# A change to a kernel

A Trainium2 kernel in raw Bass. Each change is traced through the code before it is run; then its result is given, and at the end why.

## The inputs

From the reference program:

~~~python
D_MODEL = 1024
BATCH = 1
SEQ = 512
DEPTH = 2
N_MEM = 256
NORM_EPS = 1e-6
A_HEAD_DIM = 64
A_WIDTH = D_MODEL // 2
A_HEADS = A_WIDTH // A_HEAD_DIM
A_DECAY_LORA = 64
A_ICLR_LORA = 64
A_GATE_LORA = 128
A_COLS = 3 * A_WIDTH + A_DECAY_LORA + A_ICLR_LORA + A_GATE_LORA
A_GN_EPS = 64e-5
B_HEAD_DIM = 64
B_WIDTH = D_MODEL // 2
B_HEADS = B_WIDTH // B_HEAD_DIM
B_COLS = 4 * B_WIDTH
RET_CHUNK = 128
ROPE_BASE = 10000.0
HYB_COLS = A_COLS + B_COLS
C_HEAD_DIM = 64
C_V_DIM = 2 * C_HEAD_DIM
C_HEADS = D_MODEL // C_V_DIM
Q_BLOCK = 128
REL_BUCKETS = 32
REL_MAX_DIST = 128
X_HEADS = 4
X_HEAD_DIM = D_MODEL // X_HEADS
D_FF = 4 * D_MODEL
N_EVEN = (DEPTH + 1) // 2
N_ODD = DEPTH // 2
MEM_LEN = 256
EPS = 1e-6
NEG_INF = -1e30
FORCE_SCORE = 1e4
POOL_WIDTH = D_MODEL // 2
POOL_WINDOWS = (2, 4, 8, 16)
POOL_GROUPS = len(POOL_WINDOWS)
POOL_GROUP_DIM = POOL_WIDTH // POOL_GROUPS
DN_WIDTH = D_MODEL - POOL_WIDTH
DN_HEAD_DIM = 128
DN_HEADS = DN_WIDTH // DN_HEAD_DIM
def setup_inputs(seed=0):
    out = dict(first_inputs(seed))
    for name, value in second_inputs(seed + 1).items():
        if name != "x":
            out[name + "_2"] = value
    return out
def setup_inputs(seed=0):
    import zlib
    import numpy as np
    out = dict(_drawn_inputs(seed))
    spreads = {}
    factors = {'mem_norm_w': 8.0,
     'norm_cross_w': 8.0,
     'rwkv_w2': 5.689,
     'rwkv_ln_w': 6.351,
     'rwkv_ln_b': 4.937,
     'ret_ln_w': 5.169,
     'diff_lq1': 5.17,
     'diff_lq2': 8.0,
     'diff_ln_w': 6.114,
     'a_o_norm_2': 3.269,
     'c_ln_2': 3.265,
     'c_pe_k_2': 8.0,
     'c_pe_v_2': 2.906,
     'xa_ln_2': 8.0,
     'xa_mem_ln_2': 6.455}
    for name, (base, spread) in spreads.items():
        noise = np.random.default_rng([zlib.crc32(name.encode()), seed]).standard_normal(out[name].shape)
        drawn = base * np.exp(spread * noise) if base else spread * noise
        out[name] = jnp.asarray(drawn.astype(out[name].dtype))
    for name, factor in factors.items():
        out[name] = (out[name] * factor).astype(out[name].dtype)
    return out
~~~

## The kernel

This version passes the check below. Parts that the changes do not touch are left out, as marked.

~~~python
from contextlib import ExitStack, contextmanager
from functools import partial
import math
import numpy as np
import concourse.bass as bass
from concourse import mybir
F32 = mybir.dt.float32
F32R = mybir.dt.float32r
ACT = mybir.ActivationFunctionType
ALU = mybir.AluOpType
AX = mybir.AxisListType
P = 128
# ... lines 13 to 15 left out
KD = D // P
# ... lines 17 to 74 left out
        for _, _, _, nk, _, _, padded in blocks:
# ... lines 76 to 84 left out
    out, at = {}, 0
# ... lines 86 to 144 left out
        self.sem, self.total, self.base = sem, 0, 0
# ... lines 146 to 148 left out
    def at(self, n):
        return self.base + n
class Core:
# ... lines 152 to 154 left out
        self.where, _ = place_blocks(weight_plan())
# ... lines 156 to 170 left out
        self.before = self.tri[:, 0, :]
# ... lines 172 to 176 left out
        self.lo_made = self.counter("weights_lo_made")
# ... lines 178 to 180 left out
        self.chain, self.block = ExitStack(), None
# ... lines 182 to 186 left out
        at = self.vec_at[name][0] + col
# ... lines 188 to 209 left out
        self.block = self.chain.enter_context(self.nc.Block())
    def close_chain(self):
        self.block = None
# ... lines 213 to 216 left out
    def load_block(self, sp, b, source=None, width=None, at=None):
        if b >= RAW:
            sp.wait_ge(self.lo_made.sem, (b if at is None else at) - RAW + 1)
# ... lines 220 to 234 left out
    def make_lo(self, dve, b, width):
        if b:
            dve.wait_ge(self.lo_made.sem, b)
        dve.wait_ge(self.hi_made.sem, b + 1)
        dve.tensor_tensor(self.wlo[b % SPLIT][:, 0:width], self.raw[b % RAW][:, 0:width],
                          self.whi[b % SPLIT][:, 0:width].bitcast(F32), ALU.subtract) \
           .then_inc(self.lo_made.sem, 1)
# ... lines 242 to 253 left out
def linear(c, name, x_hi, x_lo, n_tok, forms, act_evac=None, dve_evac=None, norm=None, side=None, tables=None, beside=None, start=None):
    blocks = c.where[name]
    shapes, tile = [], 0
    for (b, _, width), form in zip(blocks, forms):
# ... lines 258 to 262 left out
    for _, _, t0, n in shapes:
# ... lines 264 to 279 left out
    with c.stage("linear_tile_taken", "linear_tile_scaled") as (block, taken, scaled):
# ... lines 281 to 286 left out
            def _(sp):
                side.load(sp)
            @block.gpsimd
            def _(pool):
                side.lo_parts(pool)
        @block.sync
        def _(sp):
            if start:
                start.sp(sp)
            if tables:
                tables.issue(sp)
            for i, b in enumerate(blocks):
                c.load_ahead(sp, b[0] + 1 + RAW)
                if beside:
                    beside.sp(sp, i)
        @block.tensor
        def _(pe):
            for i, ((b, _, _), (form, w, t0, n)) in enumerate(zip(blocks, shapes)):
                pe.wait_ge(c.lo_made.sem, b + 1)
# ... lines 306 to 375 left out
        def _(act):
            if start and not late:
                start.act(act)
            work(act, c.make_hi, act_evac, act_side, late and (norm.late_roots, norm.late_row), None, beside and beside.act, start and start.act)
        @block.vector
        def _(dve):
            work(dve, c.make_lo, dve_evac, dve_side, late and (norm.late_sums, lambda dve: None), scale, beside and beside.dve)
# ... lines 383 to 418 left out
class Parts:
    def __init__(self, c, src, weight, hi, lo, name="x"):
        self.c, self.src, self.weight, self.hi, self.lo = c, src, weight, hi, lo
        self.hi_ready, self.lo_ready = c.begin(f"{name}_hi_ready"), c.begin(f"{name}_lo_ready")
# ... lines 423 to 425 left out
    def lo_part(self, dve, k):
# ... lines 427 to 432 left out
        ins.then_inc(self.lo_ready.sem, self.lo_ready.up())
    def wait_hi(self, pe, k):
        pe.wait_ge(self.hi_ready.sem, self.hi_ready.at(k + 1))
    def wait_lo(self, pe, k):
        pe.wait_ge(self.lo_ready.sem, self.lo_ready.at(k + 1))
# ... lines 438 to 466 left out
class Squares:
# ... lines 468 to 471 left out
        self.made, self.added = c.begin("square_ready"), c.begin("square_added")
# ... lines 473 to 476 left out
    def square(self, act, k):
        if k >= 3:
            act.wait_ge(self.added.sem, self.added.at(k - 2))
# ... lines 480 to 483 left out
class Added:
# ... lines 485 to 499 left out
    def act(self, act, i):
        added = self.tiles_taken
        for t in (2 * i, 2 * i + 1):
            if t < Ahead.EARLY:
                act.wait_ge(added.sem, added.at(t + 1))
                self.ahead.hi_part(act, t)
                self.ahead.squares.square(act, t)
class Norm:
# ... lines 508 to 511 left out
        self.n_tok, self.col, self.tiles_taken = n_tok, col, None
# ... lines 513 to 515 left out
        self.landed, self.square, self.added, self.spread, self.normed, self.hi_ready, self.lo_pool, self.lo_dve = \
# ... lines 517 to 534 left out
    def sums(self, pe, added=KD - 1):
        pe.wait_ge(self.added.sem, self.added.at(added))
# ... lines 537 to 544 left out
    def lo_part(self, eng, k, done):
        eng.wait_ge(self.hi_ready.sem, self.hi_ready.at(k + 1))
        eng.tensor_tensor(self.lo[:, k, :], self.buf[:, k, 0:self.n_tok], self.hi[:, k, :].bitcast(F32), ALU.subtract).then_inc(done.sem, done.up())
# ... lines 548 to 580 left out
    def emit(self, block, first=None):
# ... lines 582 to 591 left out
        def _(act):
            c.make_hi(act, first[0], first[2])
            act.wait_ge(c.source.sem, 32)
            for k in range(KD):
                self.parts.hi_part(act, k)
        @block.vector
        def _(dve):
            c.make_lo(dve, first[0], first[2])
            dve.wait_ge(c.source.sem, 32)
            for k in range(KD):
                self.parts.lo_part(dve, k)
            self.opening(dve)
    def emit_parts(self, block, first):
        c, done = self.c, self.ahead.EARLY if self.ahead else 0
        @block.scalar
        def _(act):
            if self.tiles_taken:
                act.wait_ge(self.tiles_taken.sem, self.tiles_taken.at(KD))
            for k in range(done, KD):
                self.parts.hi_part(act, k)
        @block.vector
        def _(dve):
            for k in range(done, KD):
                self.parts.lo_part(dve, k)
    def emit_whole(self, block):
        @block.sync
        def _(sp):
            self.load(sp)
        @block.scalar
        def _(act):
            self.squares(range(KD), act)
            self.roots.root(act)
            if self.hi is not None:
                self.hi_parts(range(KD), act)
        @block.vector
        def _(dve):
            self.add_squares(range(KD), dve)
            self.roots.refine(dve)
            self.apply(range(KD), dve)
        @block.tensor
        def _(pe):
            self.sums(pe)
            self.spread_roots(pe)
        if self.hi is not None:
            @block.gpsimd
            def _(pool):
                self.lo_parts(pool)
class SquaredNorm(Norm):
    def __init__(self, c, ahead, col, row):
        super().__init__(c, c.hT, T, None, ahead.hi, ahead.lo, ahead.squares.room, col, row=row, ahead=ahead)
        self.tiles_taken = c.counter("linear_tile_taken")
    def square_last(self, act):
        act.wait_ge(self.added.sem, self.added.at(0))
        act.activation(self.buf[:, 1, :], self.src[:, KD - 1, :], ACT.Square).then_inc(self.square.sem, self.square.up())
    def add_last(self, dve):
        dve.wait_ge(self.square.sem, self.square.at(1))
        dve.tensor_tensor(self.buf[:, 0, :], self.buf[:, 0, :], self.buf[:, 1, :], ALU.add).then_inc(self.added.sem, self.added.up())
# ... lines 649 to 653 left out
class FinalNorm:
    def __init__(self, c, norm, weight, sum_taken, taken, out):
        self.c, self.norm, self.weight, self.taken, self.out = c, norm, weight, taken, out
        self.sum_taken = lambda k: sum_taken.at(taken + k + 1)
        self.residual = sum_taken
        self.squared, self.added, self.summed, self.spread, self.applied, self.stored = \
# ... lines 660 to 664 left out
    def square(self, act, k):
        act.wait_ge(self.residual.sem, self.sum_taken(k))
        if k >= 3:
            act.wait_ge(self.added.sem, self.added.at(k - 2))
# ... lines 669 to 673 left out
    def finish_pe(self, pe, banks_free):
        c = self.c
        banks_free(pe)
        pe.wait_ge(self.added.sem, self.added.at(KD - 1))
# ... lines 678 to 700 left out
class DoubleNorm(Norm):
# ... lines 702 to 722 left out
    def late_sums(self, dve):
        for i, buf in enumerate((self.buf2, self.buf)):
            for k in range(1, KD):
                dve.wait_ge(self.square.sem, self.square.at(KD * i + k + 1))
                self.c.link(dve, dve.tensor_tensor(buf[:, 0, :], buf[:, 0, :], buf[:, k, :], ALU.add), self.added)
# ... lines 728 to 736 left out
    def late_products(self, pe, t):
        n = self.n_tok // P
        if t == 2:
            pe.wait_ge(self.added.sem, self.added.at(2 * (KD - 1)))
# ... lines 741 to 763 left out
    def emit(self, block, first=None):
        self.parts = Parts(self.c, self.src, None, self.hi, self.lo)
        @block.scalar
        def _(act):
            for k in range(KD):
                self.parts.hi_part(act, k)
        @block.vector
        def _(dve):
            for k in range(KD):
                self.parts.lo_part(dve, k)
HT = T // 2
FIRST, SECOND = slice(0, HT), slice(HT, T)
class MixedTokens:
    def __init__(self, c, x_hi, x_lo, sb, scratch):
        self.c, self.x = c, scratch
        self.t_hi, self.t_lo = ([sb(f"mlp_t_{part}{i}", [P, 4, HT], F32R)[:, :, :] for i in range(3)] for part in ("hi", "lo"))
        self.scaled, self.made, self.hi_ready, self.lo_ready = (c.begin(n) for n in ("scaled", "tokens_mixed", "mixed_hi_ready", "mixed_lo_ready"))
# ... lines 781 to 790 left out
    def mix(self, dve, out, a, b):
        dve.tensor_tensor(out, a, b, ALU.subtract).then_inc(self.made.sem, self.made.up())
    def mix_first(self, dve):
        dve.wait_ge(self.scaled.sem, self.scaled.at(4))
        self.mix(dve, self.t1, self.t3, self.t1)
    def mix_others(self, dve):
        dve.wait_ge(self.scaled.sem, self.scaled.at(8))
        dve.wait_ge(self.made.sem, self.made.at(1))
        self.mix(dve, self.t3, self.t2, self.t3)
        dve.wait_ge(self.made.sem, self.made.at(2))
        self.mix(dve, self.t2, self.t2, self.t1)
        dve.wait_ge(self.made.sem, self.made.at(3))
        self.mix(dve, self.t4, self.t4, self.t2)
# ... lines 804 to 806 left out
    def lo_part(self, dve, n):
        dve.wait_ge(self.hi_ready.sem, self.hi_ready.at(n + 1))
        dve.tensor_tensor(self.parts[n][1], self.kept[n], self.parts[n][0].bitcast(F32), ALU.subtract).then_inc(self.lo_ready.sem, self.lo_ready.up())
def mlp(c, name, following=None, final=None):
    G = FF // 512
    blocks = c.where[name]
    b0, off0, _ = blocks[0]
# ... lines 814 to 820 left out
    SMALL = 5
    with c.memory() as sb:
        x_hi, x_lo = c.ahead.hi, c.ahead.lo
        norm = SquaredNorm(c, c.ahead, sb("norm_col", [P, 5, NT]), sb("norm_row", [P, T])[:, :])
        room = sb("mlp_u", [P, 8, T])
        u = room[:, 0:4, :]
        u_hi, u_lo = ([sb(f"mlp_u_{part}{i}", [P, 4, T], F32R) for i in range(2)] for part in ("hi", "lo"))
        s1 = room[:, 4:8, SECOND]
# ... lines 829 to 831 left out
        with c.stage("relu_ready", "u_ready", "u_hi_ready", "u_lo_ready", "sum_taken", "step_hi_made", "step_lo_made", "weights_mixed",
                     "copied", "products_added") as \
                (block, relu_ready, u_ready, u_hi_ready, u_lo_ready, sum_taken, step_hi, step_lo, weights_mixed, copied, added):
            norm.emit(block)
            mixed = MixedTokens(c, x_hi, x_lo, sb, room)
# ... lines 837 to 845 left out
            raw_quarter = lambda n, i: c.raw[(b0 + n) % RAW][:, BW // 2 * i:BW // 2 * i + BW // 2].rearrange("p (k w) -> p k w", w=HT)
            slot_half = lambda w, s: w[(b0 + steps[s][0]) % SPLIT][:, BW // 2 * steps[s][1]:BW // 2 * steps[s][1] + BW // 2].rearrange("p (k w) -> p k w", w=HT)
            def factors(n):
                a11, a12, a21, a22 = raw_quarter(n, 0), raw_quarter(n, 1), raw_quarter(n + 1, 0), raw_quarter(n + 1, 1)
                return a11, a12, a21, a22, [(a11, 0), (a12, 0), (a11, 3), (a21, 2), (a22, 0), (s1, 1), (a12, 4)]
            def groups(eng, group, counts):
                group(0, lambda f: f(0))
                with eng.Fori(0, (G - 2) // 2) as turn:
                    for g in (1, 2):
                        group(g, lambda f: (f(g + 2) - f(g)) * turn + f(g))
                for signal, n in counts:
                    signal.up(n, G - 1)
            @block.sync
            def _(sp):
                with sp.Fori(0, G - 1) as g:
                    for j in range(4):
                        sp.wait_ge(c.lo_made.sem, 4 * g + (b0 + (1, 2, 4, 4)[j]))
                        sp.dma_start(c.raw[(b0 + j) % RAW][:, :], stream[4 * g + (4 + j), :, :]) \
                          .then_inc(c.landed[(b0 + j) % RAW].sem, 16)
                c.loaded += 4 * (G - 1)
                c.load_ahead(sp, blocks[-1][0] + 1 + RAW)
            def weights_landed(eng, at, n):
                b = b0 + n(1)
                eng.wait_ge(c.landed[b % RAW].sem, at(lambda g: 16 * ((b0 + n(g)) // RAW + 1)))
            @block.scalar
            def _(act):
                def hi_part(at, n):
                    b = b0 + n(1)
                    weights_landed(act, at, n)
                    act.wait_ge(c.tile_done.sem, at(lambda g: c.tiles_end[b0 + n(g) - SPLIT]))
                    act.activation(c.whi[b % SPLIT][:, :], c.raw[b % RAW][:, :], ACT.Copy).then_inc(c.hi_made.sem, 1)
                def step_part(at, s):
                    *_, sources = factors(2)
                    source, mixed_before = sources[s]
                    if s in (0, 1, 4):
                        weights_landed(act, at, lambda g: 4 * g + (3 if s == 4 else 2))
                    else:
                        act.wait_ge(weights_mixed.sem, at(lambda g: weights_mixed.at(4 * g + mixed_before)))
# ... lines 884 to 887 left out
                    act.activation(slot_half(c.whi, s), source, ACT.Copy).then_inc(step_hi.sem if s < SMALL else c.hi_made.sem, 1)
# ... lines 889 to 894 left out
                def group(g, at):
# ... lines 896 to 902 left out
                    if g == 0:
                        act.wait_ge(c.tile_done.sem, tile0 + 4)
                        mixed.hi_part(act, 3)
                    if g:
                        act.wait_ge(added.sem, at(lambda g: added.at(7 * g)))
# ... lines 908 to 922 left out
                c.make_hi(act, b0 + 1, BW)
                mixed.scale(act, range(4), norm.parts.weight)
                norm.roots.root(act)
                mixed.scale(act, range(4, 8), norm.parts.weight)
                mixed.hi_part(act, 0)
                mixed.hi_part(act, 1)
                norm.late_row(act)
                mixed.hi_part(act, 2)
                groups(act, group, [(step_hi, SMALL), (copied, 1)])
                u_ready.up(4, G)
                u_hi_ready.up(4, G)
                c.make_hi(act, b0 + 4 * G - 2, BW)
                c.make_hi(act, b0 + 4 * G - 1, BW)
                for n in range(2):
                    if n == 1 and b0 + 4 * G < len(c.blocks):
                        c.make_hi(act, b0 + 4 * G, c.blocks[b0 + 4 * G][2])
                    if ahead:
                        if n == 0:
                            ahead.wait_combined(act)
                        for k in ((0, 1, 2), (3, 4, 5, 6))[n]:
                            act.wait_ge(sum_taken.sem, sum_taken.at(8 * (G - 1) + k + 1))
                            ahead.hi_part(act, k)
                if ending:
# ... lines 946 to 951 stand in the diff
                    b = b0 + n(1)
# ... lines 953 to 964 stand in the diff
                        dve.wait_ge(step_hi.sem, at(lambda g: step_hi.at(SMALL * g + s + 1)))
                    else:
                        dve.wait_ge(c.hi_made.sem, at(lambda g: b0 + 4 * g + s - 2))
                    dve.tensor_tensor(slot_half(c.wlo, s), sources[s][0], slot_half(c.whi, s).bitcast(F32), ALU.subtract) \
                       .then_inc(step_lo.sem if s < SMALL else c.lo_made.sem, 1)
                def relu_tile(t):
                    dve.wait_ge(c.tile_done.sem, tile0 + t + 1)
                    dve.scalar_tensor_tensor(whole[t][0], c.ps[:, t, :], 0.0, whole[t][1], ALU.max, ALU.mult).then_inc(relu_ready.sem, 1)
                def add(at, n, out, a, b, step, known=0):
                    dve.wait_ge(c.tile_done.sem, at(lambda g: tile0 + ends[4 * g + 1] + step + 1))
                    if known:
                        dve.wait_ge(added.sem, at(lambda g: added.at(7 * g + known)))
                    dve.tensor_tensor(out, a, b, ALU.add).then_inc(added.sem, 1)
                def relu_part(at, p):
                    x, row = pieces[p]
                    dve.wait_ge(added.sem, at(lambda g: added.at(7 * g + (1, 4, 5, 7)[p])))
                    dve.scalar_tensor_tensor(x, x, 0.0, row, ALU.max, ALU.mult).then_inc(relu_ready.sem, 1)
                def u_part(h, at, shift, p):
                    dve.wait_ge(u_hi_ready.sem, at(lambda g: u_hi_ready.at(4 * (g + shift) + p + 1)))
                    x, hi, lo = (pieces[p][0], u_place(u_hi, p, h), u_place(u_lo, p, h)) if shift else (u[:, p, :], u_hi[0][:, p, :], u_lo[0][:, p, :])
                    dve.tensor_tensor(lo, x, hi.bitcast(F32), ALU.subtract).then_inc(u_lo_ready.sem, 1)
                def sum_part(at, t, ends_at):
# ... lines 987 to 1010 stand in the diff
                    step_part(at, 4)
                    if g == 0:
                        for t in range(4):
                            u_part(0, at, 0, t)
                    dve.wait_ge(u_lo_ready.sem, at(lambda g: u_lo_ready.at(4 * g + 4)))
                    dve.wait_ge(copied.sem, at(lambda g: copied.at(g + 1)))
                    add(at, 0, pieces[0][0], first_product[:, :, :], product(1), 1)
                    relu_part(at, 0)
                    if g:
                        dve.wait_ge(added.sem, at(lambda g: added.at(7 * g)))
                    add(at, 1, sums[0], first_product[:, :, :], product(2), 2)
                    step_part(at, 5)
                    if g == 0:
                        dve.wait_ge(mixed.lo_ready.sem, mixed.lo_ready.at(4))
# ... lines 1025 to 1037 left out
                    u_part(g + 1, at, 1, 2)
                    u_part(g + 1, at, 1, 3)
                    for t in range(4):
                        sum_part(at, t, lambda g: ends[4 * g + 3])
                norm.add_last(dve)
                c.make_lo(dve, b0 + 1, BW)
                mixed.mix_first(dve)
                norm.roots.refine(dve)
                mixed.mix_others(dve)
                for n in range(3):
                    mixed.lo_part(dve, n)
                dve.wait_ge(norm.row_ready.sem, norm.row_ready.at(1))
# ... lines 1050 to 1056 stand in the diff
                for t in range(4, 8):
                    sum_part(lambda f: f(G - 1), t, lambda g: ends[4 * g - 1])
                c.make_lo(dve, b0 + 4 * G - 1, BW)
                if ahead:
                    ahead.combine(dve)
                for t in range(8):
                    if t == 4 and b0 + 4 * G < len(c.blocks):
                        c.make_lo(dve, b0 + 4 * G, c.blocks[b0 + 4 * G][2])
                    if ahead and t:
                        ahead.lo_part(dve, t - 1)
                    sum_part(lambda f: f(0), t, lambda g: ends[4 * G - 3])
                    if ending and t >= 2:
# ... lines 1069 to 1073 left out
            def _(pe):
                def weights(at, n, k):
                    b = b0 + n(1)
                    pe.wait_ge(c.lo_made.sem, at(lambda g: b0 + n(g) + 1))
                    return [w[b % SPLIT][:, :].rearrange("p (k w) -> p k w", k=k) for w in (c.whi, c.wlo)]
                def hidden_first():
                    at = lambda f: f(0)
                    for j in range(2):
                        whi, wlo = weights(at, lambda g: j, KD)
                        for i in range(2):
                            t = 2 * j + i
                            cols = slice(P * i, P * i + P)
                            pe.wait_ge(norm.tiles_taken.sem, norm.tiles_taken.at(KD - 3 + t))
# ... lines 1087 to 1096 left out
                def hidden(g, at):
                    for s, (_, _, x) in enumerate(steps):
                        if s < SMALL:
                            pe.wait_ge(step_lo.sem, at(lambda g: step_lo.at(SMALL * g + s + 1)))
                        else:
                            pe.wait_ge(c.lo_made.sem, at(lambda g: b0 + 4 * g + s - 2))
                        if g == 0 and s < 4:
                            pe.wait_ge(relu_ready.sem, relu_ready.at(s + 1))
                        elif s == 0:
                            pe.wait_ge(added.sem, at(lambda g: added.at(7 * g)))
                        elif s == 4:
                            pe.wait_ge(copied.sem, at(lambda g: copied.at(g + 1)))
                        elif s > 4:
                            pe.wait_ge(added.sem, at(lambda g: added.at(7 * g + s - 4)))
                        if g == 0 and x in ("t1", "t2", "t3", "t4"):
                            pe.wait_ge(mixed.lo_ready.sem, mixed.lo_ready.at({"t1": 1, "t3": 2, "t2": 3, "t4": 4}[x]))
                        whi, wlo = slot_half(c.whi, s), slot_half(c.wlo, s)
                        hi, lo = mixed.operands[x]
# ... lines 1115 to 1138 left out
                def group(g, at):
                    hidden(g, at)
                    back(g, at, lambda g: 4 * g + 4, g > 0)
                hidden_first()
                groups(pe, group, [])
                c.tile_done.up(ends[-1])
                back(G - 1, lambda f: f(G - 1), lambda g: 4 * g + 2, True)
                if ending:
                    ending.finish_pe(pe, lambda pe: pe.wait_ge(added.sem, added.at(7 * (G - 1))))
            if ending:
                @block.sync
                def _(sp):
                    ending.finish_sp(sp)
# ... lines 1152 to 1161 left out
class QuarterNorm(Norm):
# ... lines 1163 to 1176 left out
    def open_squares(self):
        self.tile_squared, self.tile_added = self.c.begin("kk_ready"), self.c.begin("kk_summed")
        self.square, self.added = self.tile_squared, self.tile_added
    def start(self):
        super().start()
        self.square, self.added = self.tile_squared, self.tile_added
# ... lines 1183 to 1187 left out
    def act(self, act, i):
        for t in (2 * i, 2 * i + 1):
            act.wait_ge(self.tiles_taken.sem, self.tiles_taken.at(t + 1))
# ... lines 1191 to 1215 left out
    def lo_quarters(self, which, dve):
        for n in which:
            src, hi, lo = self.places[n]
            dve.wait_ge(self.parts_hi.sem, self.parts_hi.at(n + 1))
            dve.tensor_tensor(lo, src, hi.bitcast(F32), ALU.subtract).then_inc(self.parts_lo.sem, self.parts_lo.up())
    def mix(self, dve, out, a, b):
        dve.tensor_tensor(out, a, b, ALU.subtract).then_inc(self.made.sem, self.made.up())
# ... lines 1223 to 1227 left out
    def mix_first(self, dve):
        dve.wait_ge(self.parts_lo.sem, self.parts_lo.at(1))
        dve.wait_ge(self.normed.sem, self.normed.at(8))
        self.mix(dve, self.x11, self.x12, self.x11)
        self.lo_quarters((1, 2), dve)
    def mix_others(self, dve):
        dve.wait_ge(self.made.sem, self.made.at(1))
        self.mix(dve, self.x12, self.x22, self.x12)
        dve.wait_ge(self.parts_lo.sem, self.parts_lo.at(3))
        dve.wait_ge(self.made.sem, self.made.at(2))
        self.mix(dve, self.x22, self.x22, self.x11)
        dve.wait_ge(self.made.sem, self.made.at(3))
        self.mix(dve, self.x21, self.x21, self.x22)
def linear_by_quarters(c, name, quarters, out, tiles_taken, kv_tiles):
# ... lines 1242 to 1249 left out
    s1 = [quarters.x22, quarters.x11]
    first_product, sums = quarters.x12[:, 0:2, :], [quarters.x12[:, 2:4, :], quarters.x21[:, 0:2, :], quarters.x21[:, 2:4, :]]
    with c.stage("step_hi_made", "step_lo_made", "weights_mixed", "copied", "products_added") as (block, step_hi, step_lo, weights_mixed, copied, added):
# ... lines 1253 to 1258 left out
        def factors(n):
            a11, a12, a21, a22 = quarter(tops[n], 0), quarter(tops[n], 1), quarter(tops[n] + 1, 0), quarter(tops[n] + 1, 1)
            return a11, a12, a21, a22, [None, None, (a11, 3), (a21, 2), (a22, 0), (s1[n], 1), (a12, 4)]
# ... lines 1262 to 1264 left out
        def _(sp):
            for n in range(units):
                for b in (tops[n] + RAW, tops[n] + RAW + 1):
                    if b < len(c.blocks):
                        c.load_block(sp, b, at=tops[n] + 1 + RAW)
                        c.loaded += 1
        @block.scalar
        def _(act):
            def step_part(n, s):
                source, mixes = factors(n)[-1][s]
                if mixes:
                    act.wait_ge(weights_mixed.sem, weights_mixed.at(4 * n + mixes))
# ... lines 1277 to 1285 left out
            for n in range(units):
                step_part(n, 2)
                step_part(n, 3)
                if n:
                    act.wait_ge(added.sem, added.at(7 * n))
# ... lines 1291 to 1300 left out
        def _(dve):
            def mix(n, i, out, a, b, op):
                if i:
                    dve.wait_ge(weights_mixed.sem, weights_mixed.at(4 * n + i))
                if i >= 2:
                    dve.wait_ge(c.lo_made.sem, tops[n] + 1)
                dve.tensor_tensor(out, a, b, op).then_inc(weights_mixed.sem, weights_mixed.up())
            def step_part(n, s):
# ... lines 1309 to 1312 left out
                done = step_lo if s < 6 else c.lo_made
                dve.tensor_tensor(half(c.wlo, n, s), factors(n)[-1][s][0], half(c.whi, n, s).bitcast(F32), ALU.subtract) \
                   .then_inc(done.sem, done.up() if s < 6 else 1)
            def add(n, out, a, s, known=0):
                dve.wait_ge(c.tile_done.sem, base + 7 * n + s + 1)
                if known:
                    dve.wait_ge(added.sem, added.at(7 * n + known))
                dve.tensor_tensor(out, a, product(n, s), ALU.add).then_inc(added.sem, added.up())
            def first_mixes(n):
                a11, _, a21, a22, _ = factors(n)
# ... lines 1323 to 1329 left out
            for n in range(units):
                a11, a12, _, _, _ = factors(n)
# ... lines 1332 to 1339 left out
                if n:
                    dve.wait_ge(added.sem, added.at(7 * n))
# ... lines 1342 to 1360 left out
        def _(pe):
            for n in range(units):
                for s, (_, _, x) in enumerate(steps):
                    if s in (0, 1, 6):
                        pe.wait_ge(c.lo_made.sem, tops[n] + (2 if s == 6 else 1))
                    else:
                        pe.wait_ge(step_lo.sem, step_lo.at(4 * n + s - 1))
                    if s == 4:
                        pe.wait_ge(copied.sem, copied.at(n + 1))
                    elif s > 4:
                        pe.wait_ge(added.sem, added.at(7 * n + s - 4))
                    if n == 0 and s < 4:
                        pe.wait_ge(tiles_taken.sem, tiles_taken.at(kv_tiles - 3 + s))
# ... lines 1374 to 1385 left out
def output_and_cross(c, sb, out_name, y, cross):
# ... lines 1387 to 1419 left out
    added = Added(c, c.ahead)
# ... lines 1421 to 1423 left out
        self.norm, self.taken = norm, c.counter("linear_tile_taken")
# ... lines 1425 to 1477 left out
        S = lambda n: c.ps[:, n % 2, :].rearrange("p (i m) -> p i m", m=M)
# ... lines 1479 to 1607 left out
        def _(act):
            for k in range(4) if early else ():
                early.hi_part(act, k)
            for j in range(n):
                if center:
                    act.wait_ge(centered.sem, centered.at(j + 1))
                act.activation(buf[:, j, :], y[:, j, :], ACT.Square).then_inc(square.sem, square.up())
        @block.vector
        def _(dve):
            if center:
                for j in range(n):
                    dve.wait_ge(mean.sem, mean.at(j + 1))
                    dve.scalar_tensor_tensor(y[:, j, :], c.ps[:, 4 + j, :], -1.0 / dim, y[:, j, :], ALU.mult, ALU.add) \
                       .then_inc(centered.sem, centered.up())
            for k in range(4) if early else ():
                early.lo_part(dve, k)
        @block.scalar
        def _(act):
            roots.root(act)
            for k in range(4, KD) if early else ():
                early.hi_part(act, k)
        @block.vector
        def _(dve):
            roots.refine(dve)
            for j in range(n):
                dve.wait_ge(spread.sem, spread.at(j + 1))
                if center:
                    dve.wait_ge(centered.sem, centered.at(j + 1))
                if gain:
                    ins = dve.scalar_tensor_tensor(y[:, j, :], y[:, j, :], gain(j), c.ps[:, 4 + j % 4, :], ALU.mult, ALU.mult)
                else:
                    ins = dve.tensor_tensor(y[:, j, :], y[:, j, :], c.ps[:, 4 + j % 4, :], ALU.mult)
                ins.then_inc(normed.sem, normed.up())
            for j in range(n) if gate is not None else ():
                dve.wait_ge(normed.sem, normed.at(j + 1))
                dve.tensor_tensor(out[:, j, :], y[:, j, :], gate[:, j, :], ALU.mult).then_inc(gated.sem, gated.up())
# ... lines 1644 to 1915 left out
        def _(pe):
            for p in range(NT):
                for j in range(4):
                    mm = pe.transpose(c.ps[:, p, P * j:P * j + P], src[:, j, P * p:P * p + P], c.ident)
                mm.then_inc(turned.sem, turned.up())
        @block.scalar
        def _(act):
            for p in range(NT):
                act.wait_ge(turned.sem, turned.at(p + 1))
                act.activation(dst[:, p, :], c.ps[:, p, :], ACT.Copy).then_inc(taken.sem, taken.up())
def invert(c, W, aT, t, tT, am, x, multiply, mask, units):
# ... lines 1927 to 1932 left out
    with c.stage("am_ready", "init_done", "x_done", "x_taken", "tx_done", "t_ready", "products_done", "masked") as \
            (block, am_ready, init_done, x_done, x_taken, tx_done, t_ready, done, masked):
        @block.gpsimd
        def _(pool):
            for k in range(U + steps):
                b, u = divmod(k, U)
                if b == 0:
                    pool.wait_ge(masked.sem, masked.at(u + 1))
                if 2 <= k < U + 2:
                    pool.wait_ge(t_ready.sem, t_ready.at(2 * (k - 2) + 2))
                elif k >= U + 2:
                    pool.wait_ge(x_done.sem, x_done.at(k - 2 - U + 1))
                pool.tensor_tensor(am[k % 2], aT[u], bc(c.tri[:, 4 + b, :], 1, W), ALU.mult).then_inc(am_ready.sem, am_ready.up())
# ... lines 1946 to 1988 left out
        def _(act):
            for s in range(steps):
                act.wait_ge(x_done.sem, x_done.at(s + 1))
                if s >= 2:
                    act.wait_ge(tx_done.sem, tx_done.at(s - 1))
                act.activation(x[s % 2], c.ps[:, s % 2, 0:CH * W].rearrange("p (i t) -> p i t", t=CH), ACT.Copy) \
                   .then_inc(x_taken.sem, x_taken.up())
        @block.vector
        def _(dve):
            for u in range(U):
                mask(dve, u, done, masked)
            for u in range(U):
                dve.wait_ge(am_ready.sem, am_ready.at(u + 1))
                dve.tensor_tensor(tT[u], bc(c.eye, 1, W), am[u % 2], ALU.subtract).then_inc(t_ready.sem, t_ready.up())
# ... lines 2003 to 2005 left out
            for s in range(steps):
# ... lines 2007 to 2011 left out
                for dst, at, odd in ((t[u], 0, 0), (tT[u], 256, 1)) if b < LEVELS else ((tT[u], 256, 1),):
                    new = c.ps[:, 2 + s % 2, at:at + 32 * W].rearrange("p (i n m) -> p i n m", i=W, m=1 << b)
                    old = part(dst, b, odd)
                    dve.tensor_tensor(old, old, new, ALU.subtract).then_inc(t_ready.sem, t_ready.up())
DECAY = math.exp(-0.5)
class RwkvKeys:
    def __init__(self, c, sb, sh, a, kk, lw, cum, e, f, lora, rest, chunk_decay, mixed, tables):
        self.c, self.sh, self.k, self.gd, self.a, self.kk, self.lw, self.cum, self.e, self.f = c, sh, sh[:, 4:8, :], sh[:, 13, :], a, kk, lw, cum, e, f
        self.lora, self.rest, self.chunk_decay, self.mixed, self.tables = lora, rest, chunk_decay, mixed, tables
# ... lines 2021 to 2057 left out
    def act(self, act, i):
        c, sigmoid, mixed = self.c, self.sigmoid, self.mixed
        if i == 0:
            act.wait_ge(mixed.sem, mixed.at(1))
            act.activation(self.sh[0:64, 12, :], self.sh[0:64, 12, :], ACT.Tanh).then_inc(self.tanh.sem, self.tanh.up())
            act.wait_ge(mixed.sem, mixed.at(2))
            act.activation(self.gd, self.gd, ACT.Sigmoid).then_inc(sigmoid.sem, sigmoid.up())
        elif i in (1, 2):
# ... lines 2066 to 2069 left out
            for j in (2 * i - 2, 2 * i - 1):
                act.wait_ge(mixed.sem, mixed.at(j + 3))
# ... lines 2072 to 2115 left out
def rwkv_mixer(c, y):
    y_a = y[:, 0:4, :]
    with c.memory() as sb:
# ... lines 2119 to 2127 left out
        with c.memory() as sb2:
            x_hi, x_lo = sb2("r_x_hi", [P, KD, T], F32R), sb2("r_x_lo", [P, KD, T], F32R)
            PAD = 2
            pad, stay, rest = sb2("r_pad", [P, PAD, T + 1]), sb2("r_stay", [P, 14]), sb2("r_rest", [P, 4])
            order = [12, 13, *range(4, 12), *range(0, 4)]
            edge_set, mixed = c.begin("edge_set"), c.begin("mixed")
# ... lines 2134 to 2138 left out
            def evac(act, t, psum, done):
                if t == 0:
                    act.wait_ge(edge_set.sem, edge_set.at(3))
                if t >= PAD:
                    act.wait_ge(mixed.sem, mixed.at(t - PAD + 1))
                act.activation(pad[:, t % PAD, 1:T + 1], psum, ACT.Copy)
                act.activation(sh[:, order[t], :], psum, ACT.Copy, scale=stay[:, order[t]:order[t] + 1]).then_inc(done.sem, done.up())
            def shift(dve, t, psum, done):
                dve.wait_ge(done.sem, done.at(t + 1))
                now = sh[:, order[t], :]
                dve.scalar_tensor_tensor(now, pad[:, t % PAD, 0:T], c.v("rwkv_mu", order[t]), now, ALU.mult, ALU.add).then_inc(mixed.sem, mixed.up())
# ... lines 2150 to 2168 left out
            def _(pe):
                for j in range(4):
                    pe.matmul(c.ps[:, 4 + j, :], g2[:, P * j:P * j + P], gd, start=True, stop=True).then_inc(gate_ready.sem, gate_ready.up())
            @block.vector
            def _(dve):
                for k in range(4, KD):
                    early.lo_part(dve, k)
                for j in range(4):
                    dve.tensor_scalar(r[:, j, :], r[:, j, :], c.v("rwkv_ln_w", j), c.v("rwkv_ln_b", j), ALU.mult, ALU.add) \
                       .then_inc(gained.sem, gained.up())
                for j in range(4):
                    dve.wait_ge(gained.sem, gained.at(j + 1))
                    dve.tensor_tensor(r[:, j, :], r[:, j, :], v[:, j, :], ALU.add).then_inc(bonus_added.sem, bonus_added.up())
                for j in range(4):
                    dve.wait_ge(gate_ready.sem, gate_ready.at(j + 1))
                    dve.wait_ge(bonus_added.sem, bonus_added.at(j + 1))
                    dve.tensor_tensor(y_a[:, j, :], c.ps[:, 4 + j, :], r[:, j, :], ALU.mult).then_inc(gated.sem, gated.up())
    return early, GateDone(gated)
def rwkv_tokens(c, keys, r, k, v, tok_a, tok_b, tok_k, tok_v):
    mixed, product = keys.mixed, tok_k
    kk, b_end, k_end = keys.kk, keys.cum, keys.f
    with c.stage("turned", "turned_taken", "bonus_ready", "swapped", "decayed", "bonus_added") as (block, turned, taken, bonus, summed, decayed, bonus_added):
        @block.tensor
        def _(pe):
# ... lines 2193 to 2196 left out
            pe.wait_ge(mixed.sem, mixed.at(10))
# ... lines 2198 to 2216 left out
        def _(act):
            act.wait_ge(mixed.sem, mixed.at(14))
            for n, (dst, bank) in enumerate(((tok_v, 4), (tok_a, 4), (tok_b, 0), (tok_k, 4))):
                if n == 1:
                    act.wait_ge(bonus.sem, bonus.at(4))
                elif n == 3:
                    act.wait_ge(summed.sem, summed.at(4))
                for p in range(NT):
                    act.wait_ge(turned.sem, turned.at(NT * n + p + 1))
                    act.activation(dst[:, p, :], c.ps[:, bank + p, :], ACT.Copy).then_inc(taken.sem, taken.up())
        @block.vector
        def _(dve):
            by_chunk = lambda ap: ap.rearrange("p j (c t) -> p (j c) t", t=CH)
            decays = bc(keys.chunk_decay.rearrange("p j c -> p (j c)"), 2, CH)
            dve.wait_ge(mixed.sem, mixed.at(14))
# ... lines 2232 to 2259 left out
        left, right, _, _ = kinds[n // NT]
        if n >= 2:
            pe.wait_ge(masked.sem, masked.at(n - 1))
        for h, j, rows, _ in heads:
# ... lines 2264 to 2306 left out
        def _(act):
            for p in range(NT):
                act.wait_ge(z_done.sem, z_done.at(p + 1))
                if p >= 2:
                    act.wait_ge(u0_done.sem, u0_done.at(p - 1))
                act.activation(z[p % 2], c.ps[:, p % 2, :], ACT.Copy).then_inc(z_taken.sem, z_taken.up())
                act.wait_ge(w_done.sem, w_done.at(p + 1))
                act.activation(wT[p].rearrange("p j c t -> p c j t"),
                               c.ps[:, 2 + 4 * (p % 2):4 + 4 * (p % 2), 0:4 * CH].rearrange("p c (j t) -> p c j t", t=CH), ACT.Copy).then_inc(w_taken.sem, w_taken.up())
        @block.vector
        def _(dve):
            dve.memset(state[:, 0, :, :], 0.0).then_inc(state_set.sem, state_set.up())
            for p in range(NT):
                dve.wait_ge(u0_done.sem, u0_done.at(p + 1))
                dve.tensor_copy(u0[p], c.ps[:, 4 + p % 2, :]).then_inc(u0_taken.sem, u0_taken.up())
# ... lines 2322 to 2360 left out
        def _(act):
            for n, p, i, half in chunks:
                act.wait_ge(carried_done.sem, carried_done.at(n + 1))
                act.activation(r[:, :, CH * n:CH * n + CH], c.ps[:, 4 + i, 0:4 * CH].rearrange("p (j t) -> p j t", t=CH), ACT.Copy) \
                   .then_inc(carried_taken.sem, carried_taken.up())
# ... lines 2366 to 2403 left out
        c, taken = self.c, self.c.signals["linear_tile_taken"]
# ... lines 2405 to 2524 left out
            def _(pool):
                pool.memset(state[:, :, :, :], 0.0).then_inc(state_set.sem, state_set.up())
            @block.scalar
            def _(act):
                for p in range(NT):
                    act.wait_ge(o_done.sem, o_done.at(p + 1))
                    if p >= 2:
                        act.wait_ge(summed.sem, summed.at(p - 1))
                    act.activation(square[:, p % 2, :], c.ps[:, 4 + p % 2, :], ACT.Square).then_inc(square_ready.sem, square_ready.up())
                    roots[p].root(act)
# ... lines 2535 to 2584 left out
class Pooling:
    PAD = 16
    def __init__(self, c, y_pool, u, s1, s2, inv, edge, w, norm):
        self.c, self.x, self.u, self.s1, self.s2, self.inv, self.edge, self.w, self.norm = c, y_pool, u, s1, s2, inv, edge, w, norm
        self.tables = Tables(c, "nsa_tables_landed", (inv[:, :, :], "pool_inv"), (w[:, :, :], "pool_w"))
        self.step, self.x_ready, self.done, self.scaled = (c.begin(n) for n in ("step", "x_ready", "y_done", "scaled"))
# ... lines 2591 to 2604 left out
    def dve(self, dve, i):
        c, step, PAD, taken = self.c, self.step, self.PAD, self.c.signals["linear_tile_taken"]
        u, s1, s2 = self.u, self.s1, self.s2
# ... lines 2608 to 2616 left out
        if i == 4:
            self.tables.wait(dve)
            for g in range(4):
# ... lines 2620 to 2623 left out
                dve.tensor_tensor(self.x[:, g, 0:PAD], self.edge[:, g, :], u[:, g, PAD:2 * PAD], ALU.subtract).then_inc(self.x_ready.sem, self.x_ready.up())
        if i in (8, 9):
            self.norm.normalise_source(dve, range(4 * (i - 8), 4 * (i - 8) + 4))
def pool_delta_mixer(c, y):
    H, W = 4, 4
    y_dn = y[:, 4:8, :]
    with c.memory() as sb:
# ... lines 2631 to 2634 left out
        with c.memory() as sb2:
            x_hi, x_lo = c.ahead.hi, c.ahead.lo
            RING, PAD = 3, Pooling.PAD
            pad = sb2("g_pad", [P, RING, W - 1 + T])
            u, sums = sb2("p_u", [P, 4, PAD + T]), sb2("p_sums", [P, 2 * 4 * (PAD + T)])
            s1, s2 = (sums[:, 4 * (PAD + T) * n:4 * (PAD + T) * (n + 1)].rearrange("p (g t) -> p g t", g=4) for n in range(2))
# ... lines 2641 to 2646 left out
                def _(dve):
                    dve.memset(pad[:, :, 0:W - 1], 0.0).then_inc(edge_set.sem, edge_set.up())
# ... lines 2649 to 2707 left out
def delta_prepare(c, sb, ab, q, k, v, d, d_beta, tok_w, tok_v, tok_k, chunk_decay, carry, q_root):
# ... lines 2709 to 2722 left out
    with c.stage("tables_landed", "act_step", "step", "square_ready", "sum_ready", "spread", "norm_ready", "turned", "turned_taken", "cols_done", "copied",
# ... lines 2724 to 2727 left out
        def _(sp):
            sp.dma_start(pick[:, :, :], c.dram["pick_row"]).then_inc(landed.sem, landed.up(16))
            sp.dma_start(ab_consts[:, :], c.dram["delta_consts"]).then_inc(landed.sem, landed.up(16))
            sp.wait_ge(landed.sem, landed.at(32))
# ... lines 2732 to 2802 left out
        def _(dve):
# ... lines 2804 to 2818 left out
            dve.tensor_tensor(to_end[:, :], end_col, g_col, ALU.subtract).then_inc(to_end_ready.sem, to_end_ready.up())
# ... lines 2820 to 2837 left out
        def _(pool):
            pool.wait_ge(decay_step.sem, decay_step.at(3))
            pool.tensor_tensor(d[:, :, :], d[:, :, :], bc(c.upto, 1, 4 * H), ALU.mult).then_inc(masked.sem, masked.up())
def delta_chunks(c, sb, work, q, tT, attnT, u0, wT, tok_w, tok_v, tok_k, chunk_decay, carry, q_root, o_buf, gate, y):
# ... lines 2842 to 2861 left out
        def _(act):
            for p in range(NT):
                act.wait_ge(w_done.sem, w_done.at(p + 1))
                act.activation(wT[:, p, :, :, :], c.ps[:, 2 + 2 * (p % 2):4 + 2 * (p % 2), 0:4 * CH].rearrange("p g (m t) -> p g m t", t=CH), ACT.Copy) \
                   .then_inc(w_taken.sem, w_taken.up())
        @block.vector
        def _(dve):
            for p in range(NT):
                dve.wait_ge(u0_done.sem, u0_done.at(p + 1))
                dve.tensor_copy(u0[:, p, :], c.ps[:, p % 2, :]).then_inc(u0_taken.sem, u0_taken.up())
    o = o_buf.rearrange("p h t -> p (h t)").rearrange("p (n v) -> p n v", v=2 * P)
    square, sums, col = sb("g_square", [P, 2, 2, P]), sb("g_sums", [P, 2 * T // CH]), sb("g_o_col", [P, 5, 2 * T // CH])
    with c.stage("ws_done", "new_ready", "delta_done", "decayed", "state_ready", "carried_done", "o_done", "carried_taken", "y_ready", "o_taken", "norm_ready",
# ... lines 2875 to 2884 left out
        at = lambda hh: slice(P * hh, P * hh + P)
# ... lines 2886 to 2944 left out
        def _(dve):
# ... lines 2946 to 2966 left out
            for n, p, i, tok in chunks:
# ... lines 2968 to 2974 left out
                dve.tensor_tensor(new[:, n % 2, :], u0[:, p, 2 * P * i:2 * P * i + 2 * P], c.ps[:, 0, 0:2 * P], ALU.subtract).then_inc(new_ready.sem, new_ready.up())
# ... lines 2976 to 3010 left out
                def _(dve):
                    dve.memset(kvc[:, NSA_GROUPS, :], 0.0).then_inc(cleared.sem, cleared.up())
# ... lines 3013 to 3041 left out
class Compressed:
# ... lines 3043 to 3140 left out
    def dve(self, dve, i):
# ... lines 3142 to 3145 left out
        elif i == 6:
            self.bias_table.wait(dve)
            for m in range(2):
# ... lines 3149 to 3154 left out
                dve.tensor_tensor(x, x, bc(top, 2, N_CMP), ALU.subtract).then_inc(self.shifted.sem, self.shifted.up())
# ... lines 3156 to 3185 left out
    at = lambda s, m: slice(2 * m + s, 2 * m + s + 1)
# ... lines 3187 to 3191 left out
        def _(pool):
            for j in range(NSA_HEADS // 2):
                pool.tensor_scalar(q[:, j, :], q[:, j, :], inv_slope[:, j:j + 1], 1.0, ALU.mult, ALU.mult).then_inc(q_scaled.sem, q_scaled.up())
            for n, (j, i) in enumerate(units):
                pool.wait_ge(inv_ready.sem, inv_ready.at(n + 1))
                for s, m in pieces:
                    x, gate = prob[n % 3][s, m][:, 0:P * (i + 1)], gates[:, i, 3 * (2 * j + s) + 1 + m:3 * (2 * j + s) + 2 + m]
                    pool.tensor_scalar(x, x, inv[:, n % 3, at(s, m)], gate, ALU.mult, ALU.mult).then_inc(probs.sem, probs.up())
# ... lines 3200 to 3324 left out
            def _(sp):
                sp.dma_start(c.vec[:, :], dram["vectors"]).then_inc(c.source.sem, c.source.up(16))
                c.load_ahead(sp, 1)
                sp.dma_start(c.hT[:, :, :], dram["x"]).then_inc(c.source.sem, c.source.up(16))
                sp.dma_start(c.masks[:, :, :], dram["masks"]).then_inc(landed.sem, landed.up(16))
                sp.dma_start(c.tri[:, :, :], dram["tri"]).then_inc(landed.sem, landed.up(16))
                sp.dma_start(c.keep[:, :], dram["chunk_keep"]).then_inc(landed.sem, landed.up(16))
                c.load_ahead(sp, RAW)
# ... lines 3333 to 3403 left out
~~~

## The check

Each version is built for the chip and then run in the instruction-level simulator with its race detector on. The run must end, and the outputs must be finite and agree with the reference within bounds. A version can fail by a data race, a semaphore race, a deadlock, NaN or inf, wrong values, a read of memory that it has not written, or a refusal by the build. The simulator fills memory that was never written with NaN and refuses most reads of bytes that still belong to an earlier tile.

## Change 1, to the kernel above

~~~diff
--- before.py
+++ after.py
@@ -946,6 +946,27 @@
                     for k in range(KD):
                         ending.square(act, k)
                     ending.finish_act(act)
+            @block.gpsimd
+            def _(pool):
+                def mix(at, n, out, a, b, op):
+                    if n:
+                        pool.wait_ge(weights_mixed.sem, at(lambda g: weights_mixed.at(4 * g + n)))
+                    if n >= 2:
+                        pool.wait_ge(step_lo.sem, at(lambda g: step_lo.at(SMALL * g + (1, 2)[n - 2])))
+                    pool.tensor_tensor(out, a, b, op).then_inc(weights_mixed.sem, 1)
+                def group(g, at):
+                    a11, a12, a21, a22, _ = factors(2)
+                    weights_landed(pool, at, lambda g: 4 * g + 2)
+                    weights_landed(pool, at, lambda g: 4 * g + 3)
+                    if g:
+                        pool.wait_ge(c.lo_made.sem, at(lambda g: b0 + 4 * g))
+                    else:
+                        pool.wait_ge(mixed.lo_ready.sem, mixed.lo_ready.at(3))
+                    mix(at, 0, s1, a21, a22, ALU.add)
+                    mix(at, 1, a21, a11, a21, ALU.subtract)
+                    mix(at, 2, a11, s1, a11, ALU.subtract)
+                    mix(at, 3, a12, a12, a11, ALU.subtract)
+                groups(pool, group, [(weights_mixed, 4)])
             @block.vector
             def _(dve):
                 def lo_part(at, n):
@@ -953,12 +974,6 @@
                     dve.wait_ge(c.hi_made.sem, at(lambda g: b0 + n(g) + 1))
                     dve.tensor_tensor(c.wlo[b % SPLIT][:, :], c.raw[b % RAW][:, :],
                                       c.whi[b % SPLIT][:, :].bitcast(F32), ALU.subtract).then_inc(c.lo_made.sem, 1)
-                def mix(at, n, out, a, b, op):
-                    if n:
-                        dve.wait_ge(weights_mixed.sem, at(lambda g: weights_mixed.at(4 * g + n)))
-                    if n >= 2:
-                        dve.wait_ge(step_lo.sem, at(lambda g: step_lo.at(SMALL * g + (1, 2)[n - 2])))
-                    dve.tensor_tensor(out, a, b, op).then_inc(weights_mixed.sem, 1)
                 def step_part(at, s):
                     *_, sources = factors(2)
                     if s < SMALL:
@@ -987,24 +1002,15 @@
                     dve.wait_ge(c.tile_done.sem, at(lambda g: tile0 + ends_at(g) + t + 1))
                     dve.tensor_tensor(c.hT[:, t, :], c.hT[:, t, :], c.ps[:, 4 + t % 4, :], ALU.add).then_inc(sum_taken.sem, 1)
                 def group(g, at):
-                    a11, a12, a21, a22, _ = factors(2)
-                    weights_landed(dve, at, lambda g: 4 * g + 2)
-                    weights_landed(dve, at, lambda g: 4 * g + 3)
-                    if g:
-                        dve.wait_ge(weights_mixed.sem, at(lambda g: weights_mixed.at(4 * g)))
-                    mix(at, 0, s1, a21, a22, ALU.add)
-                    mix(at, 1, a21, a11, a21, ALU.subtract)
                     step_part(at, 0)
                     step_part(at, 1)
                     if g == 0:
                         relu_tile(2)
                         relu_tile(3)
-                    mix(at, 2, a11, s1, a11, ALU.subtract)
                     if g:
                         for t in range(4, 8):
                             sum_part(at, t, lambda g: ends[4 * g - 1])
                     step_part(at, 2)
-                    mix(at, 3, a12, a12, a11, ALU.subtract)
                     step_part(at, 3)
                     if g == 0:
                         mixed.lo_part(dve, 3)
@@ -1050,7 +1056,7 @@
                 dve.wait_ge(mixed.lo_ready.sem, mixed.lo_ready.at(3))
                 relu_tile(0)
                 relu_tile(1)
-                groups(dve, group, [(weights_mixed, 4), (step_lo, SMALL), (added, 7)])
+                groups(dve, group, [(step_lo, SMALL), (added, 7)])
                 for signal, n in ((relu_ready, 4), (u_lo_ready, 4), (sum_taken, 8)):
                     signal.up(n, G)
                 c.make_lo(dve, b0 + 4 * G - 2, BW)
~~~

### Trace

1. The hunks in the diff's order, without judgement.
 - Hunk 1 adds a `block.gpsimd` body. It holds `mix` and a `group` with two `weights_landed` waits, a wait on `c.lo_made` (g > 0) or `mixed.lo_ready` (g = 0), four `tensor_tensor` ops on `s1` and the raw quarters `a11..a22`, and `groups(pool, ..., [(weights_mixed, 4)])`.
 - Hunk 2 removes `mix` from the vector body.
 - Hunk 3 removes from the vector `group` the names from `factors(2)`, two landed waits, the wait on `weights_mixed.at(4 * g)` and the four mixes.
 - Hunk 4 drops `(weights_mixed, 4)` from the vector's `groups` call.
 No PSUM bank, tile or shape changes.

2. Operand legality on the new engine. `s1 = room[:, 4:8, SECOND]` and each `raw_quarter` viewed as `"p (k w) -> p k w", w=HT` are SBUF views. HT = 256, so a quarter is [128, 4, 256], like `s1`. The Trainium skill's PSUM page forbids GPSIMD any PSUM operand, and none appears here. `invert` already issues `pool.tensor_tensor`. In-place output such as `a21 = a11 - a21` reads and writes the same elements in place. Nothing to refuse here.

3. Are the four mixes ordered against each other on Pool? The Trainium skill's GPSIMD page warns that consecutive Pool instructions are not a barrier between its cores. Here mix 1 waits `weights_mixed.at(4 * g + 1)`, mix 2 waits 4g+2 and mix 3 waits 4g+3. In group 0 these are 1, 2, 3 over the base; in group 1 they are 5, 6, 7. So mix 0's read of `a21` ends before mix 1 overwrites it, and mix 2's new `a11` is complete before mix 3 reads it. `if n: pool.wait_ge(weights_mixed.sem, ...)` closes this.

4. Do the mixes overwrite weights that the vector or scalar engine still needs? The sources are s=0 `a11`, s=1 `a12`, s=2 `a11` after 3 mixes, s=3 `a21` after 2, s=4 `a22`, s=5 `s1` after 1, s=6 `a12` after 4. Mix 2 overwrites `a11` after `step_lo.at(5g + 1)`; that increment is the vector's read of old `a11`, itself behind `step_hi`, the scalar read. Mix 3 overwrites `a12` after `step_lo.at(5g + 2)`, the end of step 1. For g = 0 the values are 1 and 2; for g = 1, 6 and 7. No step reads old `a21`. Both directions are covered.

5. Can a vector step now read a quarter before Pool has mixed it? The vector's `step_part` has no direct wait on `weights_mixed`. It waits `step_hi.at(SMALL * g + s + 1)`, or `c.hi_made` for s = 5, 6. The scalar side waits `weights_mixed.at(4 * g + mixed_before)` before producing that part. Thus Pool mix 2 precedes scalar step 2, which precedes vector step 2. For s = 5 and 6 the vector waits `b0 + 4g + 3` and `b0 + 4g + 4` on `hi_made`, incremented by the same scalar steps. The chain through the scalar engine is complete, including for the removed landed waits: scalar steps 0, 1 and 4 wait for landing themselves.

6. Does the first write of `s1` trample token data? `room` is also MixedTokens' scratch. The vector formerly reached mix 0 after `dve.wait_ge(mixed.lo_ready.sem, mixed.lo_ready.at(3))`; Pool now has the same wait for g = 0. The third low part follows all four token mixes on the vector queue, which the skill's PSUM page calls strict FIFO, and each low part waits for its high part, so the scalar reads of the first three are over as well. Is the fourth token quarter in `s1`? The old code wrote `s1` before `mixed.lo_part(dve, 3)` and passed, so the fourth lies elsewhere; the layout lines 781 to 790 are left out. `relu_tile(0)` and `relu_tile(1)` no longer precede the write. They put their results in `whole[t]`, whose definition is left out, while `u` is `room[:, 0:4, :]`, disjoint from `s1`.

7. Does a later group rewrite `s1` too soon, now that vector order no longer protects it? Last use in group g-1 is step 5, whose vector read brings `lo_made` to `b0 + 4(g-1) + 3`, that is `b0 + 4g - 1`. Step 6 brings it to `b0 + 4g`. Pool waits for exactly `b0 + 4 * g`. For g = 1: step 5 gives b0+3, step 6 gives b0+4, the wait is b0+4. For g = 3: b0+11, b0+12, wait b0+12. At the last group, G-2, the expression is the same. Step 5's scalar read precedes its vector read. So both readers are finished before mix 0.

8. That wait also has to replace `weights_mixed.at(4 * g)`. Scalar step 6 of g-1 waits for `weights_mixed.at(4 * (g-1) + 4)`, equal to 4g, and the vector's step 6 follows it. So lo_made at `b0 + 4g` implies all four earlier mixes and their increments. No two increments of `weights_mixed` from different groups can overlap.

9. Are the raw slots loaded and not reloaded under Pool? Pool waits for landing of 4g+2 and 4g+3. The loads for j = 2, 3 wait for `lo_made >= 4 * g + b0 + 4`; this is step 6 of group g, after mix 3. So block 4g+6 cannot land in the slot while Pool still reads 4g+2, and the landed count cannot advance past Pool's wait early.

10. Could the engines wait in a ring? Group 0: lo_ready 3 comes from vector work before `groups`. Pool runs mixes 0 and 1. Vector step 0 needs only a scalar part of unmixed `a11`. Its `step_lo` 1 frees mix 2, which frees scalar step 2 and then vector step 2; step 1 gives `step_lo` 2 and frees mix 3, which feeds step 6. Each dependency points back to earlier vector work. Group 1's wait on b0+4 needs step 6 of group 0 only, and the vector does not stop for Pool beforehand in a way that Pool cannot serve. The full scalar order is left out (lines 896 to 902 and 908 to 922), but the vector kept its step order and Pool adds no demand other than these.

11. Counters. `weights_mixed` is raised by `up(4, G - 1)` once, now in the Pool call, matching four increments in each of G-1 groups. `at` uses `base`, so emitting the scalar body earlier does not change its values. `groups` works through `eng.Fori`, with affine values as for the other engines. The semaphore name also serves `linear_by_quarters`, where the vector increments it; Pool's last increment precedes step 6's vector work, and Pool's first follows lo_ready 3, so the two increment sources are ordered across stages.

12. Does a left-out vector line (1025 to 1037) still use a removed name or the `s1` quarter? That cannot be told from the printed lines. The diff removes exactly four mix calls, 0 to 3, a complete set.

13. Weighing: no certain fault was found. The riskiest new access is Pool's write of `s1` in groups after the first; `pool.wait_ge(c.lo_made.sem, at(lambda g: b0 + 4 * g))` closes it. What remains is another user of `s1` in left-out lines, a possible race only. The forecast is a pass.

Verdict before the run: it passes the check (chance of passing: 87 in 100).

### Result

The version passed the check. It also gave the right result on a Trainium2 chip.

## Why change 1 passed

A near version failed with a data race:

~~~text
RaceCondition: Single-core race (core 0)
WRITE(mlp_u) without proper synchronization with prior op WRITE(mlp_u) which is Pool instruction #34, but this WRITE is only synchronized with Pool instructions through #33.
Prior Instruction I-7208 :  PL TensorTensor wait:S[linear_tile_taken]>=66 out=[dt.float32@mlp_u_set+2304:[[4096, 128], [512, 4], [1, 256]]] in=[dt.float32@w_raw2_set:[[2048, 128], [1, 1024]], dt.float32@w_raw2_set+1024:[[2048, 128], [1, 1024]]] op=AluOpType.add  update:S[weights_mixed]++1
[cut]
~~~

From that version to this one:

~~~diff
--- before.py
+++ after.py
@@ -962,5 +962,5 @@
                         pool.wait_ge(c.lo_made.sem, at(lambda g: b0 + 4 * g))
                     else:
-                        pool.wait_ge(norm.tiles_taken.sem, norm.tiles_taken.at(KD))
+                        pool.wait_ge(mixed.lo_ready.sem, mixed.lo_ready.at(3))
                     mix(at, 0, s1, a21, a22, ALU.add)
                     mix(at, 1, a21, a11, a21, ALU.subtract)
~~~

The likeliest place to break is the first write of `s1`. `s1 = room[:, 4:8, SECOND]` lies inside `mlp_u`, which `MixedTokens(c, x_hi, x_lo, sb, room)` takes as scratch for the token quarters. While the mixes ran on the vector engine, its own wait on `mixed.lo_ready.at(3)` before `groups` held the write back. On Pool that order is gone, so Pool carries the wait itself: `pool.wait_ge(mixed.lo_ready.sem, mixed.lo_ready.at(3))`.

The near version waited on `norm.tiles_taken.at(KD)` instead. Its message names that Pool instruction: a wait on `linear_tile_taken`, output `mlp_u_set+2304`, which is 4·512 + 256, the start of `s1`. A later write of `mlp_u` had no order against it. The other party is cut; likely it is a token scale or token mix, which come after that signal. The third low part stands after `mixed.mix_others(dve)` on the vector engine and waits for its high part, so its increment puts the token writes before Pool's.

Later groups are held by `c.lo_made` at `b0 + 4 * g`, reached when step 6 of the previous group ends, after the last read of `s1` in step 5. The deciding rule comes from the message: two writes of one SBUF place need proper synchronization, here Pool's wait.

The trace in hindsight. The forecast was right. Step 6 decided it: it asked whether Pool's first write of `s1` could hit token data, and closed it with the third low part, the very line that differs from the near version. Steps 7 and 8 recount correctly: step 5 brings `lo_made` to `b0 + 4g - 1`, step 6 to `b0 + 4g`. 

Step 6 inferred from the old code that the fourth token quarter lies outside `s1`, with the layout and `whole` left out; steps 10 and 12 also left lines unseen. The run settles these doubts for the simulator, and the correct chip run is separate evidence. Step 13 ranked the later groups' writes of `s1` as riskiest, but the near version failed on the wait of the first group.

To carry over. When work moves from one engine's queue to another, list every wait the old queue had passed before it, including those outside the moved block, and check that the new engine waits for the last earlier writer and the last earlier readers of each reused scratch buffer.
